# A change to a kernel

A Trainium2 kernel in Tile. Each change is traced through the code before it is run; then its result is given, and at the end why.

## The inputs

From the reference program:

~~~python
D_MODEL = 1024
BATCH = 1
SEQ = 256
DEPTH = 2
N_MIXERS = 2
A_CONFIGS = ((128, 1), (512, 4), (2048, 16))
A_GROUPS = len(A_CONFIGS)
A_HEADS = 16
A_HEAD_DIM = D_MODEL // A_HEADS
A_WIDTH = A_HEADS * A_HEAD_DIM
N_BUCKETS = 32
MAX_DISTANCE = 2048
B_HEADS = 4
B_DK = D_MODEL // 2 // B_HEADS
B_DV = D_MODEL // B_HEADS
B_QK = B_HEADS * B_DK
B_V = B_HEADS * B_DV
B_GATE_RANK = 16
B_TAU = 16.0
B_CHUNK = 64
B_IN = 2 * B_QK + B_V + B_GATE_RANK + B_V
D_FF = 2816
CONV_W = 3
EPS = 1e-6
NEG_INF = -1e30
N_A = (DEPTH + 1) // 2
N_B = DEPTH // 2
kernel_name = "hybrid_dilated_gla_convffn"
_drawn_inputs = setup_inputs
def setup_inputs(seed: int = 0) -> dict:
    key = jax.random.key(seed)
    ks = jax.random.split(key, 24)
    f32 = jnp.float32
    nrm = lambda k, shape, s: jax.random.normal(k, shape, f32) * s
    D = D_MODEL
    return {
        "x": nrm(ks[0], (BATCH, SEQ, D), 1.0),
        "c": nrm(ks[1], (BATCH, D), 1.0),
        "w_in_a": nrm(ks[2], (N_A, D, A_GROUPS * 3 * A_WIDTH), D ** -0.5),
        "w_out_a": nrm(ks[3], (N_A, A_WIDTH, D), A_WIDTH ** -0.5),
        "rel_bias": nrm(ks[4], (N_BUCKETS, A_GROUPS * A_HEADS), 0.5),
        "w_in_b": nrm(ks[5], (N_B, D, B_IN), D ** -0.5),
        "w_gate_b": nrm(ks[6], (N_B, B_GATE_RANK, B_QK), B_GATE_RANK ** -0.5),
        "b_gate_b": nrm(ks[7], (N_B, B_QK), 0.1),
        "gnorm_b": 1.0 + nrm(ks[8], (N_B, B_DV), 0.02),
        "w_out_b": nrm(ks[9], (N_B, B_V, D), B_V ** -0.5),
        "norm_mix": 1.0 + nrm(ks[10], (DEPTH, D), 0.02),
        "norm_ffn": 1.0 + nrm(ks[11], (DEPTH, D), 0.02),
        "w_ada": nrm(ks[12], (DEPTH, D, 6 * D), 0.5 * D ** -0.5),
        "b_ada": nrm(ks[13], (DEPTH, 6 * D), 0.02),
        "w_up": nrm(ks[14], (DEPTH, D, 2 * D_FF), D ** -0.5),
        "conv_w": nrm(ks[15], (DEPTH, CONV_W, 2 * D_FF), CONV_W ** -0.5),
        "conv_b": nrm(ks[16], (DEPTH, 2 * D_FF), 0.02),
        "w_down": nrm(ks[17], (DEPTH, D_FF, D), D_FF ** -0.5),
        "norm_final": 1.0 + nrm(ks[18], (D,), 0.02),
    }
def setup_inputs(seed=0):
    import zlib
    import numpy as np
    out = dict(_drawn_inputs(seed))
    spreads = {}
    factors = {'b_gate_b': 6.001,
     'gnorm_b': 8.0,
     'norm_mix': 6.756,
     'norm_ffn': 6.659,
     'conv_b': 6.834,
     'norm_final': 2.894}
    for name, (base, spread) in spreads.items():
        noise = np.random.default_rng([zlib.crc32(name.encode()), seed]).standard_normal(out[name].shape)
        drawn = base * np.exp(spread * noise) if base else spread * noise
        out[name] = __import__('jax').numpy.asarray(drawn.astype(out[name].dtype))
    for name, factor in factors.items():
        out[name] = (out[name] * factor).astype(out[name].dtype)
    return out
~~~

## The kernel

This version passes the check below. Parts that the changes do not touch are left out, as marked.

~~~python
import math
from contextlib import ExitStack, contextmanager
import numpy as np
import concourse.bass as bass
import concourse.tile as tile
from concourse import mybir
from concourse.masks import make_identity
from concourse._compat import with_exitstack
F32 = mybir.dt.float32
EXP_LN = "natural_log_exp_and_others"
F32R = mybir.dt.float32r
U32 = mybir.dt.uint32
AF = mybir.ActivationFunctionType
ALU = mybir.AluOpType
P = 128
D = 1024
T = 256
KT = D // P
E = 64
NPAIR = 8
NG = 3
FF = 2816
NFF = FF // P
NH_B = 4
CH = 64
EPS = 1e-6
NEG = -1e30
CONFIGS = ((128, 1), (512, 4), (2048, 16))
N_BUCKETS = 32
MAX_DISTANCE = 2048
ROWS = ((0, 512), (2, 128), (1, 128))
NROW = 768
KEYS = T + 2 * CH
C_BADA = 0
C_NMIX = C_BADA + 96
C_NFFN = C_NMIX + 16
C_NFIN = C_NFFN + 16
C_BG = C_NFIN + 8
C_GN = C_BG + 4
C_CW = C_GN + 2
C_CB = C_CW + 2 * 3 * 44
C_END = C_CB + 2 * 44
ADA_ORDER = [x for kt in range(KT) for x in ((0, kt), (1, kt))]
# ... lines 44 to 47 left out
def trunk(ctx: ExitStack, tc: tile.TileContext, I, out):
    nc = tc.nc
    PSUM = bass.MemoryType.PSUM
    const = ctx.enter_context(tc.tile_pool(name="const", bufs=1))
    state = ctx.enter_context(tc.tile_pool(name="state", bufs=1))
    wraw = ctx.enter_context(tc.tile_pool(name="wraw", bufs=4))
    wspl = ctx.enter_context(tc.tile_pool(name="wspl", bufs=3))
    tmp = ctx.enter_context(tc.tile_pool(name="tmp", bufs=3))
    psum = ctx.enter_context(tc.tile_pool(name="psum", bufs=2, space=PSUM))
    dram = ctx.enter_context(tc.tile_pool(name="dram", bufs=1, space=bass.MemoryType.DRAM))
    cycle = iter("pstspsts" * 1000)
    def bank(name="ps", tag=None):
        tag = tag or next(cycle)
        return psum.tile([P, 512], F32, tag=tag, name=name, bufs={"p": 2, "s": 4, "t": 2}[tag])
    mm = nc.tensor.matmul
    def exp_ln_after(last):
        with tc.issue_after(last.ins):
            nc.scalar.preload_act_table_set(EXP_LN)
    c_row = wspl.tile([P, 2048], F32, tag="whi", name="c_row")
    nc.scalar.dma_start(c_row[:1, :D], I["c"])
    x_all = state.tile([P, KT, T], F32, name="x_all")
    x = [x_all[:, kt, :] for kt in range(KT)]
    for i in range(2):
        nc.sync.dma_start(x_all[:, 4 * i : 4 * i + 4, :], I["xR"][:, 4 * i : 4 * i + 4, :])
    small = const.tile([P, C_END], F32, name="small")
    nc.scalar.dma_start(small[:, :C_CW], I["small"][:, :C_CW])
    tab = const.tile([33, 48], F32, name="tab")
    nc.scalar.dma_start(tab[:32, :], I["rel_bias"])
    nc.vector.memset(tab[32:33, :], 1.0)
    oh = wspl.tile([P, 2048], F32, tag="whi", name="oh")
    nc.scalar.dma_start(oh[:33, :NROW], I["onehot"])
    def col(at):
        return small[:, at : at + 1]
    ones_d = const.tile([P, P], F32, name="ones_d")
    nc.vector.memset(ones_d, 1.0 / D)
    eps = const.tile([P, 1], F32, name="eps")
    nc.vector.memset(eps, EPS)
    ident = const.tile([P, P], F32, name="ident")
    make_identity(nc, ident)
    one_b = const.tile([P, 32], F32, name="one_b")
    def scale_terms(sub):
        at = C_BADA + 24 * sub + 8
        b = small[:, at : at + 96].rearrange("p (l k) -> p l k", l=2)[:, :, 0:KT]
        g = small[:, (C_NMIX, C_NFFN)[sub] :][:, 0:16].rearrange("p (l k) -> p l k", l=2)
        return nc.vector.scalar_tensor_tensor(one_b[:, 16 * sub : 16 * sub + 16].rearrange("p (l k) -> p l k", l=2), b, 1.0, g,
                                              op0=ALU.add, op1=ALU.mult)
    c_bc = const.tile([P, D], F32, name="c_bc")
    for n in range(2):
        ps = bank("cb", "t")
        last_c = mm(ps, ones_d[:1, :], c_row[:1, 512 * n : 512 * n + 512], start=True, stop=True)
        silu = nc.scalar.activation(c_bc[:, 512 * n : 512 * n + 512], ps, AF.Silu, scale=float(D))
    mod = {}
    def ada_chunk(l, n, dmas=1):
        raw = wraw.tile([P, 2048], F32, tag="raw", name="ada_raw")
        for i in range(dmas):
            c = slice(2048 * i // dmas, 2048 * (i + 1) // dmas)
            nc.sync.dma_start(raw[:, c], I["w_ada"][l, n][:, c])
        for s in range(2):
            piece, kt = ADA_ORDER[2 * n + s]
            dot = tmp.tile([P, 1], F32, tag="dot", name="dot", bufs=4)
            w = raw[:, D * s : D * s + D]
            nc.vector.tensor_tensor_reduce(
                w, w, c_bc, op0=ALU.mult, op1=ALU.add, scale=1.0, scalar=0.0, accum_out=dot,
            )
            m = state.tile([P, 1], F32, tag=f"mod{l}{piece}{kt}", name="mod")
            b = col(C_BADA + 48 * l + 8 * piece + kt)
            if piece in (1, 4):
                g = col((C_NMIX if piece == 1 else C_NFFN) + 8 * l + kt)
                b1 = (16 if piece == 4 else 0) + 8 * l + kt
                last = nc.scalar.activation(m, dot, AF.Identity, scale=g, bias=one_b[:, b1 : b1 + 1])
            else:
                last = nc.scalar.activation(m, dot, AF.Identity, bias=b)
            mod[l, piece, kt] = m
        return last
    last_load, copied, last_lo = [None], [None], [None]
    def split(src, n, dmas=1, after=((), ()), late=(), low=()):
        raw = wraw.tile([P, 2048], F32, tag="raw", name="raw")
        for i in range(dmas):
            c = slice(n * i // dmas, n * (i + 1) // dmas)
            last_load[0] = nc.sync.dma_start(raw[:, c], src[:, c])
        hi = wspl.tile([P, 2048], F32R, tag="whi", name="whi")
        lo = wspl.tile([P, 2048], F32R, tag="wlo", name="wlo")
        for i in range(0, n, n // 2):
            c = slice(i, i + n // 2)
            with behind(*after[i > 0]):
                copied[0] = nc.scalar.copy(hi[:, c], raw[:, c])
        for i in range(0, n, n // 2):
            c = slice(i, i + n // 2)
            with behind(*(late if i else low)):
                last_lo[0] = nc.vector.tensor_tensor(lo[:, c], raw[:, c], hi[:, c].bitcast(F32), op=ALU.subtract)
        return hi, lo
    def mm3(ps, a, b, start, stop):
        mm(ps, a[0], b[0], start=start, stop=False)
        mm(ps, a[0], b[1], start=False, stop=False)
        return mm(ps, a[1], b[0], start=False, stop=stop)
    def hpart(name, dt, n=KT):
        return [state.tile([P, T], dt, tag=f"{name}{k}", name=name) for k in range(n)]
    norm_ops = []
    def rstd_of(squares, n=D, tag=None):
        ps = bank("ms", tag)
        for i, sq in enumerate(squares):
            a = mm(ps[:, :T], ones_d, sq, start=(i == 0), stop=(i == len(squares) - 1))
        ln = tmp.tile([P, T], F32, tag="ln", name="ln", bufs=2)
        nc.scalar.activation(ln, ps[:, :T], AF.Ln, bias=eps[:, 0:1], scale=D / n)
        r = tmp.tile([P, T], F32, tag="rstd", name="rstd", bufs=2)
        norm_ops[:] = a, nc.scalar.activation(r, ln, AF.Exp, scale=-0.5)
        return r
    sums = {}
    def add_square(kt):
        sq = tmp.tile([P, T], F32, tag="sq", name="sq")
        i = nc.scalar.activation(sq, x[kt], AF.Square)
        def add(part, other):
            acc = tmp.tile([P, T], F32, tag="sqacc", name="sqacc")
            last_sum[:] = [(nc.gpsimd if kt < 3 else nc.vector).tensor_tensor(acc, sums[part], other, op=ALU.add)]
            sums[part] = acc
        part = 2 if kt < 3 else kt // 7
        if kt in (0, 3, 7):
            sums[part] = sq
        else:
            add(part, sq)
        if kt == 5:
            add(0, sums[2])
            sixth[1:] = last_sum
        if kt < 6:
            squared[0] = i
    def shift(pool, columns):
        pad = pool.tile([P, columns], F32, tag=f"pad{len(pads)}", name="pad")
        pads.append(pad)
# ... lines 176 to 179 left out
    def by_residue(ap):
        return ap.rearrange("p (i r) -> p r i", r=4)
    def in_order(ap):
        return ap.rearrange("p (r i) -> p i r", r=4)
    def grouped(ap):
        return ap.rearrange("p (r i) -> p r i", r=4)
    def as_tokens(ap):
        return ap.rearrange("p (i r) -> p i r", r=4)
# ... lines 188 to 190 left out
    def behind(*those):
        with ExitStack() as st:
            for i in those:
                st.enter_context(tc.issue_after(i.ins))
            yield
    def normed(l, sub, r, kt):
        xr = tmp.tile([P, T], F32, tag="xr", name="xr")
        a, sh = mod[l, 3 * sub + 1, kt], mod[l, 3 * sub, kt]
        nc.vector.scalar_tensor_tensor(xr, x[kt], a[:, 0:1], r, op0=ALU.mult, op1=ALU.mult)
        hi, lo = h_hi[kt][:, :], h_lo[kt][:, :]
        i = nc.scalar.activation(hi, xr, AF.Identity, bias=sh[:, 0:1])
        j = nc.vector.scalar_tensor_tensor(
            lo, xr, sh[:, 0:1], hi.bitcast(F32), op0=ALU.add, op1=ALU.subtract
        )
        chain[kt] = chain[7] = i, j
        return h_hi[kt], h_lo[kt]
    def keep_warm(n):
        ps = bank("warm")
        for i in range(n):
            mm(ps[:, :P], ones_d, ones_d, start=True, stop=True)
    early_x = [state.tile([P, T + 16], F32, tag=f"ex{k}", name="early_x") for k in range(KT)]
    last_x, last_sum = [None, None], []
    def shift_columns(l, sub):
        with behind(*chain[7]):
            for kt in range(KT):
                nc.scalar.copy(early_x[kt][:, T : T + 1], mod[l, 3 * sub, kt])
    sixth = [None]
    def scale(l, sub, kt):
        i = nc.scalar.mul(early_x[kt][:, 0:T], x[kt], mod[l, 3 * sub + 1, kt][:, 0:1])
        if kt == 5:
            sixth[:1] = [i]
    def load_early(src):
        early = wraw.tile([P, 2048], F32, tag="raw", name="raw")
        nc.sync.dma_start(early[:, 0 : KT * P], src[:, 0 : KT * P])
        return early
    def all_normed(l, sub, tag, early):
        ps = bank("early", tag)
        def products(tiles):
            for kt in tiles:
                mm(ps[:, 0 : T + 1], early[:, P * kt : P * kt + P], early_x[kt][:, 0 : T + 1],
                   start=(kt == 0), stop=(kt == KT - 1))
        products(range(2))
        r = rstd_of([sums[0], sums[1]], tag="p")
        with behind(norm_ops[0]):
            products(range(2, KT))
        def whole(out):
            dot = tmp.tile([P, 1], F32, tag="dot", name="dot", bufs=4)
            nc.scalar.copy(dot, ps[:, T : T + 1])
            nc.vector.tensor_tensor(out, ps[:, 0:T], r, op=ALU.mult)
            nc.scalar.activation(out, out, AF.Identity, bias=dot[:, 0:1])
            return out
        return [normed(l, sub, r, kt) for kt in range(KT)], whole
    def residual(l, sub, kt, ps):
        g = mod[l, 3 * sub + 2, kt]
        with behind(*(last_sum if kt == 7 else ())):
            i = last_x[kt // 7] = nc.vector.scalar_tensor_tensor(x[kt], ps, g[:, 0:1], x[kt], op0=ALU.mult, op1=ALU.add)
        if kt < 6:
            squared[1] = i
    def parts(w, at, n=P):
        return w[0][:, at : at + n], w[1][:, at : at + n]
    rows_d = dram.tile([16, NROW], F32, name="rows_d")
    at_pool = tc.tile_pool(name="att", bufs=2)
    att = at_pool.__enter__()
    shift(att, 24)
    rows = att.tile([16, NROW], F32, tag="pt", name="rows")
    def load_bias(u):
        r, both = rows_d[:, :], []
        for hh in range(2):
            b = att.tile([P, KEYS + 2], F32, tag=f"bias{hh}", name="bias")
            at = r.offset + (2 * u + hh) * NROW
            for odd in range(2):
                own = slice(CH * odd, CH * odd + CH)
                nc.sync.dma_start(b[own, 2 * CH :], bass.AP(r.tensor, at + odd, [[4, CH], [1, T + 2]]))
                nc.sync.dma_start(b[own, 0 : 2 * CH].rearrange("p (g x) -> p g x", g=2),
                                  bass.AP(r.tensor, at + 512, [[1, CH], [P, 2], [1, CH]]))
            both.append(b[:, :])
        return both
    sq = wspl.tile([P, 2048], F32, tag="wlo", name="sq").rearrange("p (k t) -> p k t", k=KT)
    with behind(last_c):
        keep_warm(4)
    nc.vector.tensor_tensor(sq[:, 0:4, :], x_all[:, 0:4, :], x_all[:, 0:4, :], op=ALU.mult)
    with behind(silu):
        for i in (4, 6):
            last_sq = nc.scalar.activation(sq[:, i : i + 2, :], x_all[:, i : i + 2, :], AF.Square)
    for n in (0, 4):
        for m in (2, 1):
            last_add = nc.vector.tensor_tensor(sq[:, n : n + m, :], sq[:, n : n + m, :], sq[:, n + m : n + 2 * m, :], op=ALU.add)
        if n == 0:
            with behind(last_add):
                last_add = scale_terms(0)
    exp_ln_after(last_sq)
    r = rstd_of([sq[:, 0, :], sq[:, 4, :]])
    rows_ps, at = [], 0
    with behind(norm_ops[0]):
        keep_warm(3)
        for i, (g, n) in enumerate(ROWS):
            c = slice(at, at + n)
            ps = bank("rows", "tts"[i])[:16, 0:n]
            rows_ps.append((ps, c))
            mm(ps, tab[:, 16 * g : 16 * g + 16], oh[:33, c], start=True, stop=True)
            at += n
    first = norm_ops[1], last_add
    w0, h = [], []
    for kt in range(KT):
        with behind(*first):
            term = ada_chunk(0, kt, dmas=1 if kt else 2)
        h.append(normed(0, 0, r, kt))
        if kt:
            w0.append(split(I["w0"][kt], 15 * P))
        else:
            with behind(chain[0][1]):
                w0.append(split(I["w0"][kt], 15 * P, 2, after=((term,), (chain[0][0],))))
            with behind(copied[0]):
                for ps, c in rows_ps:
                    nc.scalar.copy(rows[:, c], ps)
            first = (last_lo[0],)
        if kt == 1:
            scale_terms(1)
    with tc.issue_after(last_load[0].ins):
        nc.sync.dma_start(rows_d, rows)
# ... lines 311 to 313 left out
    def next_ada():
        if rest:
            ada_chunk(*rest.pop(0))
    heads = [slice(E * hh, E * hh + E) for hh in range(2)]
    def scores(q, k):
        s = [bank("s", "s") for _ in range(4)]
        for h in range(2):
            n = T + 2 * h
            for i, (a, b) in enumerate(((0, 0), (1, 0), (0, 1))):
                for hh, e in enumerate(heads):
                    last = mm(s[2 * h + hh][:, 0:n], q[0][a][e, P * h : P * h + P], k[0][b][e, 0:n], start=(i == 0), stop=(i == 2))
        own_keys = [(h, g, hh, odd) for h in range(2) for g in (1, 2) for hh, odd in ((0, 0), (1, 1), (0, 1), (1, 0))]
        with behind(last):
            for h, g, hh, odd in own_keys:
                at = T + 2 * h + CH * (g - 1)
                e, to = heads[hh], slice(CH * odd, CH * odd + CH)
                own = slice(P * h + CH * odd, P * h + CH * odd + CH)
                last = mm(s[2 * h + hh][to, at : at + CH], q[g][e, own], k[g][e, own], start=True, stop=True)
        return s, last
    def probabilities(s, bias):
        m = tmp.tile([P, 16], F32, tag="m", name="m")
        normed_p = []
        prob = [att.tile([P, KEYS + 2], F32, tag="prob", name="prob", bufs=6) for _ in range(4)]
        for i in range(4):
            h, b = i // 2, bias[i % 2]
            n = KEYS + 2 * h
            back = bass.AP(b.tensor, b.offset + n - 1, [b.ap[0], [-1, n]])
            nc.vector.tensor_tensor_reduce(
                prob[i][:, 0:n], s[i][:, 0:n], back,
                op0=ALU.add, op1=ALU.max, scale=1.0, scalar=-3e38, accum_out=m[:, i : i + 1],
            )
        for h in range(2):
            rs, n = slice(2 * h, 2 * h + 2), KEYS + 2 * h
            nc.vector.tensor_scalar(m[:, 4:8][:, rs], m[:, 0:4][:, rs], -1.0, None, op0=ALU.mult)
            for i in (2 * h, 2 * h + 1):
                c = prob[i][:, 0:n]
                nc.scalar.activation(c, c, AF.Exp, bias=m[:, 4 + i : 5 + i], accum_out=m[:, 8 + i : 9 + i])
            nc.vector.reciprocal(m[:, 12:16][:, rs], m[:, 8:12][:, rs])
            for i in (2 * h, 2 * h + 1):
                f = m[:, 12 + i : 13 + i]
                pn = att.tile([P, KEYS], F32, tag="pn", name="pn", bufs=4)
                nc.vector.tensor_scalar(grouped(pn[:, 0:T]), by_residue(prob[i][:, 0:T]), f, None, op0=ALU.mult)
                nc.vector.tensor_scalar(pn[:, T:KEYS], prob[i][:, T + 2 * h : n], f, None, op0=ALU.mult)
                normed_p.append(pn)
        return normed_p, att.tile([P, 4, KEYS], F32, tag="pt", name="pt")
    def turn(tiles, normed_p, pt):
        for i in tiles:
            t = bank("t", "t")
            for j in range(3):
                c = slice(P * j, P * j + P)
                last = nc.tensor.transpose(t[:, c], normed_p[i][:, c], ident)
            (nc.vector.tensor_copy if i % 2 else nc.scalar.copy)(pt[:, i, :], t[:, 0:KEYS])
        return last
    def outputs(u, v, pt):
        po = bank("po", "t")
        for n in range(2):
            for hh, e in ((1, heads[1]), (0, heads[0])):
                mm(po[e, :T].rearrange("p (a b) -> p a b", a=2), v[n][:, e], pt[:, hh::2, P * n : P * n + P], start=(n == 0), stop=False)
        for r in range(4):
            for hh, e in enumerate(heads):
                at = P * (r % 2) + P + E * hh
                last = mm(po[e, CH * r : CH * r + CH], v[r // 2][:, at : at + E],
                   pt[:, r // 2 * 2 + hh, T + CH * (r % 2) : T + CH * (r % 2) + CH], start=False, stop=(r == 3))
        hi = att.tile([P, T], F32R, tag=f"ohi{u}", name="ohi", bufs=1)
        lo = att.tile([P, T], F32R, tag=f"olo{u}", name="olo", bufs=1)
        src, hv, lv = in_order(po[:, :T]), as_tokens(hi), as_tokens(lo)
        nc.scalar.copy(hv, src)
        nc.vector.tensor_tensor(lv, src, hv.bitcast(F32), op=ALU.subtract)
        o_hi.append(hi)
        o_lo.append(lo)
        return last
    last_q = [None]
    def evacuate(q, k, g, pq, pk):
        if g:
            last_q[0] = nc.scalar.mul(q[g], pq, 0.125)
            return nc.vector.tensor_copy(k[g], pk)
        qh, ql = q[0]
        nc.scalar.mul(qh, pq, 0.125)
        nc.vector.scalar_tensor_tensor(ql, pq, 0.125, qh.bitcast(F32), op0=ALU.mult, op1=ALU.subtract)
        pk = in_order(pk)
        kh, kl = (as_tokens(z[:, 0:T]) for z in k[0])
        nc.scalar.copy(kh, pk)
        return nc.vector.tensor_tensor(kl, pk, kh.bitcast(F32), op=ALU.subtract)
    def by_group(v, pv):
        copy = nc.scalar.copy
        top, low = slice(0, CH), slice(CH, P)
        copy(v[top, 0 : 2 * P], pv[top, 0 : 2 * P])
        copy(v[low, :].rearrange("p (g x) -> p g x", g=3)[:, ::2, :], pv[low, 0 : 3 * P].rearrange("p (g x) -> p g x", g=3)[:, ::2, :])
        copy(v[low, P : 2 * P], pv[top, 2 * P : 3 * P])
        copy(v[top, 2 * P : 3 * P], pv[low, P : 2 * P])
    def new_qk():
        q = [[att.tile([P, T], F32R, tag=f"q0{i}", name="q") for i in range(2)]]
        k = [[att.tile([P, T + 2], F32R, tag=f"k0{i}", name="k") for i in range(2)]]
        for z in k[0]:
            nc.gpsimd.memset(z[:, T:].bitcast(F32), 0.0)
        for g in (1, 2):
            q.append(att.tile([P, T], F32, tag=f"q{g}", name="q"))
            k.append(att.tile([P, T], F32, tag=f"k{g}", name="k"))
        return q, k
    def values(u, half, pv):
        with behind(*chain[7]):
            w = split(I["wv"][u - 1, half], 1536)
        for k4 in range(4):
            kt = 4 * half + k4
            wv = parts(w, 384 * k4, 384)
            for t in range(2):
                ht = [y[:, P * t : P * t + P] for y in h[kt]]
                end = mm3(pv[t][:, :384], ht, wv, kt == 0, kt == KT - 1)
        return end
    def queries(u, g, q, k, tag="p", after=()):
        w = split(I["wqk"][u - 2, g], 2048, after=(after, after))
        pqk = bank("pqk", tag)
        pq, pk = pqk[:, :T], pqk[:, T:]
        for kt in range(KT):
            s, e = kt == 0, kt == KT - 1
            mm3(pq, parts(w, 2 * P * kt), h[kt], s, False)
            end = mm3(pk, parts(w, 2 * P * kt + P), h[kt], False, e)
            if kt == 3:
                middle = end
        with behind(evacuate(q, k, g, pq, pk)):
            next_ada()
        return middle, end
    def by_groups(pv):
        v = [att.tile([P, NG * P], F32, tag=f"v{t}", name="v") for t in range(2)]
        for n in range(2):
            by_group(v[n], pv[n])
        return v
    def bias_of(u):
        with tc.issue_after(last_load[0].ins):
            return load_bias(u)
    b0 = [bank("pqk", tg) for tg in "ssspp"]
    pqk0 = [b[:, T * i : T * i + T] for b in b0[:3] for i in range(2)]
    pv = b0[3:]
    b1 = [bank("pqk", tg) for tg in "stt"]
    pqk1 = [b[:, T * i : T * i + T] for b in b1 for i in range(2)]
    for kt in range(KT):
        s, e = kt == 0, kt == KT - 1
        for i in range(2 * NG):
            mm3(pqk0[i], parts(w0[kt], P * i), h[kt], s and i % 2 == 0, e and i % 2 == 1)
        wv = parts(w0[kt], 6 * P, NG * P)
        for t in range(2):
            ht = [y[:, P * t : P * t + P] for y in h[kt]]
            mm3(pv[t][:, : NG * P], ht, wv, s, e)
        for i in range(2 * NG):
            mm3(pqk1[i], parts(w0[kt], 9 * P + P * i), h[kt], s and i % 2 == 0, e and i % 2 == 1)
    qk0, qk1 = new_qk(), new_qk()
    v = by_groups(pv)
    for qk, pqk, g in ((qk0, pqk0, 0), (qk1, pqk1, 0), (qk0, pqk0, 1), (qk0, pqk0, 2), (qk1, pqk1, 1), (qk1, pqk1, 2)):
        evacuate(*qk, g, pqk[2 * g], pqk[2 * g + 1])
    pv = [bank("pv", "p") for _ in range(2)]
    end = values(1, 0, pv)
    bias = bias_of(0)
    with behind(end):
        s, last = scores(*qk0)
    with behind(last):
        values(1, 1, pv)
    v0, v = v, by_groups(pv)
    before = probabilities(s, bias)
    qk = new_qk()
    with behind(last):
        end = queries(2, 0, *qk, tag="t", after=last_q)
    bias = bias_of(1)
    with behind(end[1]):
        turn((0, 1), *before)
        s, last = scores(*qk1)
    with behind(last):
        turn((2, 3), *before)
        outputs(0, v0, before[1])
    before = probabilities(s, bias)
    for u in range(2, NPAIR):
        if u > 2:
            bias = bias_of(u)
            qk = new_qk()
            with behind(last):
                queries(u, 0, *qk)
        middle, end = queries(u, 1, *qk)
        if u == 2:
            bias = bias_of(u)
            with tc.issue_after(last_load[0].ins):
                nc.sync.dma_start(x_all, I["xT"])
        with behind(middle):
            turn((0, 1), *before)
        with behind(end):
            turned = turn((2, 3), *before)
        queries(u, 2, *qk)
        pv = [bank("pv", "p") for _ in range(2)]
        end = values(u, 0, pv)
        if u < NPAIR - 1:
            end = values(u, 1, pv)
        with behind(end, turned):
            s, last = scores(*qk)
        with behind(last):
            last = outputs(u - 1, v, before[1])
        if u == NPAIR - 1:
            with behind(last):
                values(u, 1, pv)
        v = by_groups(pv)
        before = probabilities(s, bias)
    def between(n, kt):
        if (n, kt) == (0, 3):
            turn((0, 1), *before)
        elif (n, kt) == (0, 6):
            turn((2, 3), *before)
        elif (n, kt) == (1, 3):
            outputs(NPAIR - 1, v, before[1])
    def project(src, o_of, l, sub, between=None):
        ends = []
        shift_columns(l, 1)
        def tile_of(n):
            ps = [bank("py", ("sppt" if between else "ppst")[n])] * 2
            if n == 3:
                ps[1] = bank("py", "s")
            return split(src[n], 2048), ps
        def products(n, w, ps, order):
            for kt, i in order:
                with behind(*(ends[n - 2 :][:1] if (n, kt) == (2, 2) else ())):
                    e = mm3(ps[i][:, T * i : T * i + T], parts(w, 2 * P * kt + P * i), o_of(kt),
                            kt == 0 and (n == 3 or i == 0), kt == KT - 1 and (n == 3 or i == 1))
                if between and i == 1 and n < 2:
                    with behind(e):
                        between(n, kt)
            return e
        def leave(n, ps):
            for i in range(2):
                residual(l, sub, 2 * n + i, ps[i][:, T * i : T * i + T])
                add_square(2 * n + i)
                scale(l, 1, 2 * n + i)
        order = [(kt, i) for kt in range(KT) for i in range(2)]
        first = []
        if between:
            first = [tile_of(n) for n in range(2)]
            for n in range(2):
                products(n, *first[n], order[:-2])
        for n in range(4):
            w, ps = first[n] if n < len(first) else tile_of(n)
            if n == 3:
                order.sort(key=lambda x: x[1])
            ends.append(products(n, w, ps, order[-2:] if n < len(first) else order))
            if n == 3:
                early = load_early(I["w_up"][l, 0])
# ... lines 554 to 560 left out
    def ffn(l, early):
# ... lines 562 to 565 left out
        with tc.tile_pool(name=f"ffn{l}", bufs=2) as pool:
            shift(pool, 16)
            g_hi = [pool.tile([P, T], F32R, tag=f"ghi{i}", name="ghi", bufs=1) for i in range(NFF)]
            g_lo = [pool.tile([P, T], F32R, tag=f"glo{i}", name="glo", bufs=1) for i in range(NFF)]
            shift(pool, 8)
            level = {kt: [pool.tile([P, T], F32R, tag=f"lv{kt}{s}", name="lv", bufs=1) for s in range(2)] for kt in (6, 7)}
            for i in range(NFF):
# ... lines 573 to 577 left out
                if i == 0:
# ... lines 579 to 584 left out
                    with behind(*chain[5]):
                        pu = [whole(pool.tile([P, T], F32, tag="u", name="u")), pab[:, :T]]
# ... lines 587 to 598 left out
                for s in range(2):
                    f = i + NFF * s
                    cw = [col(C_CW + 132 * l + 44 * j + f) for j in range(3)]
                    r = pool.tile([P, T], F32, tag=f"r{s}", name="r")
# ... lines 603 to 609 left out
                sa = pool.tile([P, T], F32, tag="sa", name="sa")
                silu = nc.scalar.activation(sa, ab[0], AF.Silu)
                g32 = pool.tile([P, T], F32, tag="g32", name="g32")
# ... lines 613 to 643 left out
    gl_pool = tc.tile_pool(name="gla", bufs=1)
    gla = gl_pool.__enter__()
    def gt(shape, name, dt=F32, bufs=1, tag=None):
        return gla.tile(shape, dt, tag=tag or name, name=name, bufs=bufs)
# ... lines 648 to 652 left out
    PARTS = ((0, 1), (1, NH_B - 1))
# ... lines 654 to 665 left out
    def log_gates():
        with behind(*chain[5]):
            w_gl = split(I["w_glr"], 7 * 16 + P)
        ps = bank("glr", "t")
        for kt in range(KT):
            mm3(ps[:, :T], parts(w_gl, 16 * kt), h[kt], kt == 0, kt == KT - 1)
        glr = gt([16, T], "glr")
        glr_copy.append(nc.vector.tensor_copy(glr, ps[:16, :T]))
        shift(gla, 8)
        return [gates_of(*part, glr) for part in PARTS]
    def gates_of(first, n, glr):
        def new(name, tag, columns=n * T):
            return gt([P, columns], name, tag=f"{tag}{min(first, 1)}")
# ... lines 679 to 687 left out
        nc.scalar.activation(ea, ea, AF.Exp, scale=-1.0)
        nc.scalar.activation(ea, ea, AF.Ln, bias=1.0)
# ... lines 690 to 694 left out
        last = cs3[:, :, CH - 1 : CH]
# ... lines 696 to 699 left out
        nc.scalar.activation(e_d, dl, AF.Exp, scale=1.0 / 16)
        nc.scalar.activation(e_q, cs, AF.Exp, scale=-1.0 / 16)
        nc.scalar.activation(e_k, cs, AF.Exp, scale=1.0 / 16)
# ... lines 703 to 705 left out
    pv = [[bank("pv", tg) for _ in range(2)] for tg in "ps"]
# ... lines 707 to 742 left out
        part = min(hd, 1)
# ... lines 744 to 750 left out
        ps = bank("kdt", "t")
# ... lines 752 to 781 left out
    def output(hd, *state):
        normed_output(hd, products(hd, *state))
# ... lines 784 to 796 left out
    def normed_output(hd, po, after=()):
        sq = gt([P, 2 * T], "osq", bufs=1)
        nc.scalar.activation(sq, po, AF.Square)
        acc = gt([P, T], "oacc", bufs=1)
        nc.vector.tensor_tensor(acc, sq[:, 0:T], sq[:, T : 2 * T], op=ALU.add)
        with behind(*after):
            rr = rstd_of([acc], 256, "s")
        on = gt([P, 2, T], f"on{hd}")
        for et in range(2):
            nc.vector.scalar_tensor_tensor(on[:, et, :], po[:, T * et : T * et + T], col(C_GN + et), rr,
                                           op0=ALU.mult, op1=ALU.mult)
        o_n.append(on)
    r_g = []
    def level_tiles():
        tiles = []
        for tag in ("A0", "B0", "C0", "cs0"):
            tiles.append(gt([P, T], "lv", F32R, tag=tag))
            with behind(turned_keys[0]):
                nc.scalar.copy(tiles[-1], h[len(tiles) // 3][1 - len(tiles) % 2])
        return tiles[0:2], tiles[2:4]
# ... lines 817 to 820 left out
        for kt in range(KT):
# ... lines 822 to 868 left out
    ps = bank("ms")
    nc.vector.tensor_scalar(x[7], x[7], col(C_NFIN + 7), None, op0=ALU.mult)
    def turned(tiles):
        for kt in tiles:
            for t, own in enumerate(halves):
                i = nc.tensor.transpose(y_ps[t][kt // 4][:, P * (kt % 4) : P * (kt % 4) + P], x[kt][:, own], ident)
        return i
    def mean_square(parts):
        for part in parts:
            for t, own in enumerate(halves):
                i = mm(ps[:, 2 * t : 2 * t + 2], sums[part][:, own], ones_d[:, 0:2], start=(part == t == 0), stop=(part == t == 1))
        return i
    with behind(last_pd[0]):
        last = mean_square([0])
    with behind(last):
        last = turned(range(2))
    with behind(last):
        last = mean_square([1])
    with behind(last):
        turned(range(2, KT))
    ln = tmp.tile([P, 4], F32, tag="m", name="ln")
    nc.scalar.activation(ln, ps[:, 0:4], AF.Ln, bias=eps[:, 0:1])
    r = tmp.tile([P, 4], F32, tag="m", name="rstd")
    nc.scalar.activation(r, ln, AF.Exp, scale=-0.5)
    y = wspl.tile([P, 2048], F32, tag="whi", name="y")
    for half in range(2):
        for t, own in enumerate(halves):
            c = slice(512 * half, 512 * half + 512)
            d = y[:, D * t : D * t + D][:, c]
            if t:
                nc.vector.tensor_scalar(d, y_ps[t][half], r[:, 2:3], None, op0=ALU.mult)
            else:
                nc.scalar.mul(d, y_ps[t][half], r[:, 0:1])
            (nc.sync if t or not half else nc.scalar).dma_start(out[own, c], d)
def _bias_onehot():
    oh = np.zeros((33, NROW), np.float32)
    exact = N_BUCKETS // 2
    at = 0
    for g, size in ROWS:
        window, dilation = CONFIGS[g]
        dist = np.arange(512) - 255 if g == 0 else 4 * (np.arange(P) - 63)
        n = np.maximum(dist, exact).astype(np.float32)
        large = exact + (
            np.log(n / np.float32(exact)) / np.float32(math.log(MAX_DISTANCE / exact)) * np.float32(N_BUCKETS - exact)
        ).astype(np.int32)
        bucket = np.where(dist < exact, dist, np.minimum(large, N_BUCKETS - 1))
        ok = (dist >= 0) & (dist <= window) & (dist % dilation == 0) & (dist < T)
        for j in range(size):
            oh[bucket[j] if ok[j] else 32, at + j] = 1.0 if ok[j] else NEG
        at += size
    return oh
def _laid_out(a):
    A = {}
    def vec(v):
        return v.reshape(-1, P).T
    A["c"] = a["c"]
    A["small"] = np.concatenate(
        [vec(a[n]) for n in ("b_ada", "norm_mix", "norm_ffn", "norm_final", "b_gate_b", "gnorm_b", "conv_w", "conv_b")],
        axis=1,
    )
    xT = a["x"][0].T.reshape(KT, P, T).transpose(1, 0, 2)
    A["xT"], A["xR"] = xT, xT.reshape(P, KT, T // 4, 4).swapaxes(2, 3).reshape(P, KT, T)
    wa = a["w_ada"].reshape(2, D, 6, KT, P)
    wa = np.stack([wa[:, :, p, k, :] for p, k in ADA_ORDER], axis=1)
    A["w_ada"] = wa.reshape(2, 24, 2, D, P).transpose(0, 1, 4, 2, 3).reshape(2, 24, P, 2 * D)
    A["rel_bias"] = a["rel_bias"]
    A["onehot"] = _bias_onehot()
    w = a["w_in_a"][0].reshape(KT, P, NG, 3, NPAIR, P)
    qk = w[:, :, :, 0:2]
    A["w0"] = np.concatenate(
        [
            qk[:, :, :, :, 0].reshape(KT, P, 6 * P),
            w[:, :, :, 2, 0].reshape(KT, P, 3 * P),
            qk[:, :, :, :, 1].reshape(KT, P, 6 * P),
        ],
        axis=2,
    )
    A["wqk"] = qk[:, :, :, :, 2:].transpose(4, 2, 1, 0, 3, 5).reshape(6, NG, P, 2048)
    A["wv"] = w[:, :, :, 2, 1:].reshape(2, 4, P, NG, 7, P).transpose(4, 0, 2, 1, 3, 5).reshape(7, 2, P, 1536)
    def pairs(w):
        n = w.shape[1] // 256
        return w.reshape(KT, P, n, 256).transpose(2, 1, 0, 3).reshape(n, P, 2048)
    A["w_out_a"] = pairs(a["w_out_a"][0])
    A["w_out_b"] = pairs(a["w_out_b"][0])
    wu = a["w_up"].reshape(2, KT, P, 2, NFF, P)
    A["w_up"] = wu.transpose(0, 4, 2, 1, 3, 5).reshape(2, NFF, P, 2048).copy()
    A["w_up"][:, 0] = wu[..., 0, :].transpose(0, 2, 3, 1, 4).reshape(2, P, 2048)
    wd = a["w_down"].reshape(2, 2, 11, P, KT, P)
    A["w_down"] = wd.transpose(0, 4, 1, 3, 2, 5).reshape(2, KT, 2, P, 11 * P)
    wb = a["w_in_b"][0]
    wqk = wb[:, 0:1024].reshape(KT, P, 2, NH_B, P)
    A["w_qk_b"] = wqk.transpose(3, 1, 0, 2, 4).reshape(NH_B, P, 2048).copy()
    A["w_qk_b"][0] = wqk[:, :, :, 0].transpose(1, 2, 0, 3).reshape(P, 2048)
    A["w_v_b"] = wb[:, 1024:2048].reshape(4, 2, P, D).transpose(0, 2, 1, 3).reshape(4, P, 2 * D)
    A["w_glr"] = wb[:, 2048:2064].reshape(KT, P, 16).transpose(1, 0, 2).reshape(P, KT * 16)
    A["w_glr"] = np.pad(A["w_glr"], ((0, 0), (0, P - 16)))
    A["w_r_b"] = pairs(wb[:, 2064:])
    A["w_gate"] = a["w_gate_b"][0]
    s, t = np.arange(P)[:, None], np.arange(P)[None, :]
    A["causal"] = np.stack([(s // CH == t // CH) & (s <= t)] * 2, axis=1).astype(np.float32)
    return {k: np.ascontiguousarray(v) for k, v in A.items()}
def build(arrays):
    import concourse.bacc as bacc
    nc = bacc.Bacc("TRN2", target_bir_lowering=False, num_devices=1, dynamic_dma_scratch_size=4096)
    I = {
        k: nc.dram_tensor(f"in_{k}", v.shape, mybir.dt.from_np(v.dtype), kind="ExternalInput").ap()
        for k, v in arrays.items()
    }
    out = nc.dram_tensor("out_y", (T, D), F32, kind="ExternalOutput").ap()
    with tile.TileContext(nc, schedule_with_timeline_sim=True) as tc:
        trunk(tc, I, out)
    return nc
def kernel(**inputs):
    from concourse.bass_utils import run_bass_kernel_spmd
    arrays = _laid_out({k: np.asarray(v) for k, v in inputs.items()})
    nc = build(arrays)
    r = run_bass_kernel_spmd(nc, [{f"in_{k}": v for k, v in arrays.items()}], core_ids=[0])
    y = r.results[0]["out_y"]
    return np.ascontiguousarray(y.reshape(1, T, D))
~~~

## The check

Each version is built for the chip and then run in the instruction-level simulator with its race detector on. The run must end, and the outputs must be finite and agree with the reference within bounds. A version can fail by a data race, a semaphore race, a deadlock, NaN or inf, wrong values, a read of memory that it has not written, or a refusal by the build. The simulator fills memory that was never written with NaN and refuses most reads of bytes that still belong to an earlier tile. Tile gives a tile its slot at its first write; tiles of one tag take their slots in the order in which the code first writes them, while other ready work may be reordered; a deadlock over slots is found when the kernel is built.

## Change 1, to the kernel above

~~~diff
--- before.py
+++ after.py
@@ -65,6 +65,8 @@
             nc.scalar.preload_act_table_set(EXP_LN)
     c_row = wspl.tile([P, 2048], F32, tag="whi", name="c_row")
     nc.scalar.dma_start(c_row[:1, :D], I["c"])
+    c_col = const.tile([P, 2 * KT], F32, name="c_col")
+    nc.scalar.dma_start(c_col, I["c_col"])
     x_all = state.tile([P, KT, T], F32, name="x_all")
     x = [x_all[:, kt, :] for kt in range(KT)]
     for i in range(2):
@@ -91,24 +93,39 @@
         g = small[:, (C_NMIX, C_NFFN)[sub] :][:, 0:16].rearrange("p (l k) -> p l k", l=2)
         return nc.vector.scalar_tensor_tensor(one_b[:, 16 * sub : 16 * sub + 16].rearrange("p (l k) -> p l k", l=2), b, 1.0, g,
                                               op0=ALU.add, op1=ALU.mult)
+    def keep_warm(n):
+        ps = bank("warm")
+        for i in range(n):
+            mm(ps[:, :P], ones_d, ones_d, start=True, stop=True)
+    keep_warm(4)
     c_bc = const.tile([P, D], F32, name="c_bc")
     for n in range(2):
         ps = bank("cb", "t")
         last_c = mm(ps, ones_d[:1, :], c_row[:1, 512 * n : 512 * n + 512], start=True, stop=True)
         silu = nc.scalar.activation(c_bc[:, 512 * n : 512 * n + 512], ps, AF.Silu, scale=float(D))
+    silu_c = const.tile([P, 2 * KT], F32, name="silu_c")
+    silu = nc.scalar.activation(silu_c, c_col, AF.Silu)
     mod = {}
     def ada_chunk(l, n, dmas=1):
         raw = wraw.tile([P, 2048], F32, tag="raw", name="ada_raw")
         for i in range(dmas):
             c = slice(2048 * i // dmas, 2048 * (i + 1) // dmas)
             nc.sync.dma_start(raw[:, c], I["w_ada"][l, n][:, c])
+        if (l, n) == (0, 0):
+            ps = bank("mod", "t")
+            for i in range(2 * KT):
+                mm(ps[:, 2 * (i % 2) : 2 * (i % 2) + 2], raw[:, P * i : P * i + P], silu_c[:, i // 2 * 2 : i // 2 * 2 + 2],
+                   start=(i == 0), stop=(i == 2 * KT - 1))
         for s in range(2):
             piece, kt = ADA_ORDER[2 * n + s]
-            dot = tmp.tile([P, 1], F32, tag="dot", name="dot", bufs=4)
-            w = raw[:, D * s : D * s + D]
-            nc.vector.tensor_tensor_reduce(
-                w, w, c_bc, op0=ALU.mult, op1=ALU.add, scale=1.0, scalar=0.0, accum_out=dot,
-            )
+            if (l, n) == (0, 0):
+                dot = ps[:, 2 * s : 2 * s + 1]
+            else:
+                dot = tmp.tile([P, 1], F32, tag="dot", name="dot", bufs=4)
+                w = raw[:, D * s : D * s + D]
+                nc.vector.tensor_tensor_reduce(
+                    w, w, c_bc, op0=ALU.mult, op1=ALU.add, scale=1.0, scalar=0.0, accum_out=dot,
+                )
             m = state.tile([P, 1], F32, tag=f"mod{l}{piece}{kt}", name="mod")
             b = col(C_BADA + 48 * l + 8 * piece + kt)
             if piece in (1, 4):
@@ -204,10 +221,6 @@
         )
         chain[kt] = chain[7] = i, j
         return h_hi[kt], h_lo[kt]
-    def keep_warm(n):
-        ps = bank("warm")
-        for i in range(n):
-            mm(ps[:, :P], ones_d, ones_d, start=True, stop=True)
     early_x = [state.tile([P, T + 16], F32, tag=f"ex{k}", name="early_x") for k in range(KT)]
     last_x, last_sum = [None, None], []
     def shift_columns(l, sub):
@@ -272,14 +285,12 @@
     with behind(silu):
         for i in (4, 6):
             last_sq = nc.scalar.activation(sq[:, i : i + 2, :], x_all[:, i : i + 2, :], AF.Square)
-    for n in (0, 4):
-        for m in (2, 1):
-            last_add = nc.vector.tensor_tensor(sq[:, n : n + m, :], sq[:, n : n + m, :], sq[:, n + m : n + 2 * m, :], op=ALU.add)
-        if n == 0:
-            with behind(last_add):
-                last_add = scale_terms(0)
+    for m in (2, 1):
+        last_add = nc.vector.tensor_tensor(sq[:, 0:m, :], sq[:, 0:m, :], sq[:, m : 2 * m, :], op=ALU.add)
+    with behind(last_add):
+        scale_terms(0)
     exp_ln_after(last_sq)
-    r = rstd_of([sq[:, 0, :], sq[:, 4, :]])
+    r = rstd_of([sq[:, i, :] for i in (0, 4, 5, 6, 7)])
     rows_ps, at = [], 0
     with behind(norm_ops[0]):
         keep_warm(3)
@@ -289,11 +300,11 @@
             rows_ps.append((ps, c))
             mm(ps, tab[:, 16 * g : 16 * g + 16], oh[:33, c], start=True, stop=True)
             at += n
-    first = norm_ops[1], last_add
+    first = norm_ops[1:]
     w0, h = [], []
     for kt in range(KT):
         with behind(*first):
-            term = ada_chunk(0, kt, dmas=1 if kt else 2)
+            term = ada_chunk(0, kt, dmas=2 if kt < 2 else 1)
         h.append(normed(0, 0, r, kt))
         if kt:
             w0.append(split(I["w0"][kt], 15 * P))
@@ -330,9 +341,8 @@
                 own = slice(P * h + CH * odd, P * h + CH * odd + CH)
                 last = mm(s[2 * h + hh][to, at : at + CH], q[g][e, own], k[g][e, own], start=True, stop=True)
         return s, last
-    def probabilities(s, bias):
+    def maxima(s, bias):
         m = tmp.tile([P, 16], F32, tag="m", name="m")
-        normed_p = []
         prob = [att.tile([P, KEYS + 2], F32, tag="prob", name="prob", bufs=6) for _ in range(4)]
         for i in range(4):
             h, b = i // 2, bias[i % 2]
@@ -342,6 +352,9 @@
                 prob[i][:, 0:n], s[i][:, 0:n], back,
                 op0=ALU.add, op1=ALU.max, scale=1.0, scalar=-3e38, accum_out=m[:, i : i + 1],
             )
+        return prob, m
+    def probabilities(prob, m):
+        normed_p = []
         for h in range(2):
             rs, n = slice(2 * h, 2 * h + 2), KEYS + 2 * h
             nc.vector.tensor_scalar(m[:, 4:8][:, rs], m[:, 0:4][:, rs], -1.0, None, op0=ALU.mult)
@@ -358,7 +371,7 @@
         return normed_p, att.tile([P, 4, KEYS], F32, tag="pt", name="pt")
     def turn(tiles, normed_p, pt):
         for i in tiles:
-            t = bank("t", "t")
+            t = bank("t", "ttss"[i])
             for j in range(3):
                 c = slice(P * j, P * j + P)
                 last = nc.tensor.transpose(t[:, c], normed_p[i][:, c], ident)
@@ -394,8 +407,7 @@
         kh, kl = (as_tokens(z[:, 0:T]) for z in k[0])
         nc.scalar.copy(kh, pk)
         return nc.vector.tensor_tensor(kl, pk, kh.bitcast(F32), op=ALU.subtract)
-    def by_group(v, pv):
-        copy = nc.scalar.copy
+    def by_group(v, pv, copy):
         top, low = slice(0, CH), slice(CH, P)
         copy(v[top, 0 : 2 * P], pv[top, 0 : 2 * P])
         copy(v[low, :].rearrange("p (g x) -> p g x", g=3)[:, ::2, :], pv[low, 0 : 3 * P].rearrange("p (g x) -> p g x", g=3)[:, ::2, :])
@@ -433,10 +445,10 @@
         with behind(evacuate(q, k, g, pq, pk)):
             next_ada()
         return middle, end
-    def by_groups(pv):
+    def by_groups(pv, other=nc.scalar.copy):
         v = [att.tile([P, NG * P], F32, tag=f"v{t}", name="v") for t in range(2)]
         for n in range(2):
-            by_group(v[n], pv[n])
+            by_group(v[n], pv[n], (nc.scalar.copy, other)[n])
         return v
     def bias_of(u):
         with tc.issue_after(last_load[0].ins):
@@ -447,17 +459,17 @@
     b1 = [bank("pqk", tg) for tg in "stt"]
     pqk1 = [b[:, T * i : T * i + T] for b in b1 for i in range(2)]
     for kt in range(KT):
-        s, e = kt == 0, kt == KT - 1
-        for i in range(2 * NG):
-            mm3(pqk0[i], parts(w0[kt], P * i), h[kt], s and i % 2 == 0, e and i % 2 == 1)
-        wv = parts(w0[kt], 6 * P, NG * P)
-        for t in range(2):
-            ht = [y[:, P * t : P * t + P] for y in h[kt]]
-            mm3(pv[t][:, : NG * P], ht, wv, s, e)
-        for i in range(2 * NG):
-            mm3(pqk1[i], parts(w0[kt], 9 * P + P * i), h[kt], s and i % 2 == 0, e and i % 2 == 1)
+        whi, wlo = w0[kt]
+        hhi, hlo = h[kt]
+        for part, (w, y) in enumerate(((whi, hhi), (whi, hlo), (wlo, hhi))):
+            s, e = part == kt == 0, part == 2 and kt == KT - 1
+            for t in range(2):
+                mm(pv[t][:, : NG * P], y[:, P * t : P * t + P], w[:, 6 * P : 9 * P], start=s, stop=e)
+            for at, ps in ((0, pqk0), (9 * P, pqk1)):
+                for i in range(2 * NG):
+                    mm(ps[i], w[:, at + P * i : at + P * i + P], y, start=s and i % 2 == 0, stop=e and i % 2 == 1)
     qk0, qk1 = new_qk(), new_qk()
-    v = by_groups(pv)
+    v = by_groups(pv, nc.vector.tensor_copy)
     for qk, pqk, g in ((qk0, pqk0, 0), (qk1, pqk1, 0), (qk0, pqk0, 1), (qk0, pqk0, 2), (qk1, pqk1, 1), (qk1, pqk1, 2)):
         evacuate(*qk, g, pqk[2 * g], pqk[2 * g + 1])
     pv = [bank("pv", "p") for _ in range(2)]
@@ -468,25 +480,22 @@
     with behind(last):
         values(1, 1, pv)
     v0, v = v, by_groups(pv)
-    before = probabilities(s, bias)
+    before = probabilities(*maxima(s, bias))
     qk = new_qk()
     with behind(last):
         end = queries(2, 0, *qk, tag="t", after=last_q)
-    bias = bias_of(1)
+    bias1 = bias_of(1)
     with behind(end[1]):
-        turn((0, 1), *before)
         s, last = scores(*qk1)
-    with behind(last):
-        turn((2, 3), *before)
-        outputs(0, v0, before[1])
-    before = probabilities(s, bias)
+    raised = maxima(s, bias1)
     for u in range(2, NPAIR):
         if u > 2:
             bias = bias_of(u)
             qk = new_qk()
             with behind(last):
                 queries(u, 0, *qk)
-        middle, end = queries(u, 1, *qk)
+        with behind(last):
+            middle, end = queries(u, 1, *qk)
         if u == 2:
             bias = bias_of(u)
             with tc.issue_after(last_load[0].ins):
@@ -495,9 +504,18 @@
             turn((0, 1), *before)
         with behind(end):
             turned = turn((2, 3), *before)
-        queries(u, 2, *qk)
+        if u == 2:
+            turned_pt, before = before[1], probabilities(*raised)
+        middle, end = queries(u, 2, *qk)
+        if u == 2:
+            with behind(end):
+                outputs(0, v0, turned_pt)
+                turn((0, 1), *before)
         pv = [bank("pv", "p") for _ in range(2)]
         end = values(u, 0, pv)
+        if u == 2:
+            with behind(end):
+                turned = turn((2, 3), *before)
         if u < NPAIR - 1:
             end = values(u, 1, pv)
         with behind(end, turned):
@@ -508,7 +526,7 @@
             with behind(last):
                 values(u, 1, pv)
         v = by_groups(pv)
-        before = probabilities(s, bias)
+        before = probabilities(*maxima(s, bias))
     def between(n, kt):
         if (n, kt) == (0, 3):
             turn((0, 1), *before)
@@ -931,6 +949,8 @@
     wa = a["w_ada"].reshape(2, D, 6, KT, P)
     wa = np.stack([wa[:, :, p, k, :] for p, k in ADA_ORDER], axis=1)
     A["w_ada"] = wa.reshape(2, 24, 2, D, P).transpose(0, 1, 4, 2, 3).reshape(2, 24, P, 2 * D)
+    A["w_ada"][0, 0] = wa[0, :2].reshape(2, KT, P, P).transpose(2, 1, 0, 3).reshape(P, 2 * D)
+    A["c_col"] = np.repeat(vec(a["c"]), 2, axis=1)
     A["rel_bias"] = a["rel_bias"]
     A["onehot"] = _bias_onehot()
     w = a["w_in_a"][0].reshape(KT, P, NG, 3, NPAIR, P)
~~~

### Trace

1. Hunks in order.
- `c_col` [128,16] const tile, one DMA on the scalar queue.
- `keep_warm` moved up, one extra `keep_warm(4)` taking a `cycle` tag; `silu_c` [128,16]; the name `silu` is rebound.
- `ada_chunk(0,0)`: 16 matmuls into a "t" bank; `dot` becomes a PSUM column.
- Old `keep_warm` definition removed.
- Adds over `sq[:,4:8]` removed; `rstd_of` takes five squares.
- `first = norm_ops[1:]`; two DMAs for kt<2.
- `probabilities` split into `maxima` and `probabilities` (tags "m", "prob", "pn", "pt").
- `turn` takes banks "ttss"[i].
- `by_group(s)` takes a copy engine.
- Opening matmul loop reordered; first `v[1]` copied on VectorE.
- Pair 0/1 turns, `outputs(0)` and `probabilities(*raised)` moved into u == 2.
- Host: new `w_ada[0,0]` layout and `c_col`.

2. Layout of the new product. `wa[0,:2]` is [s, d, j]; reshape (s,kt,p,j), transpose(2,1,0,3) gives [p,kt,s,j]. So block i = 2kt+s of `raw` is W[d=128kt+p, j] for piece s. The rhs `silu_c[:, i//2*2 : +2]` holds columns 2kt, 2kt+1; `np.repeat(vec(c),2)` puts c[128kt+p] in both. Output columns 2s..2s+1. i=0: s=0, kt=0; i=7: s=1, kt=3, columns 6:8; i=15: s=1, kt=7, columns 14:16. The sum over d of W[d,j]·silu(c[d]) matches the old reduce. `vec` is defined at the top of `_laid_out`. `silu_c` is written by the activation before any matmul reads it, and Tile orders that read.

3. Two groups in one bank: does one `start` suffice? The Trainium skill, "PSUM — Partial Sum Buffer", says `first_mm` clears the bits of the whole bank on the written quadrants, and a later group on disjoint columns overwrites where the bit is clear. i=0 clears on all 128 partitions; i=1 overwrites columns 2:4; i=2.. accumulate. `dot = ps[:, 2s:2s+1]` is an fp32 PSUM input to ScalarE, with `scale=g` and bias in SBUF: legal.

4. Cycle shift. "pstspsts": warm0 p, warm1 s, ms t, warm3 s (before: p, s, t). Tags after this land one step later; each untagged bank seen here is written, read and released without needing another of its tag.

5. Early "t" sequence (2 slots): cb0, cb1, ms, rows0, rows1, mod. cb0/cb1 are freed by Silu. ms takes cb0's slot and is freed by `Ln`. rows0 and rows1 then hold both slots. Their only readers:
`with behind(copied[0]): for ps, c in rows_ps: nc.scalar.copy(rows[:, c], ps)`.
`mod` is first written after rows0 and rows1 in code order, so it needs one of them released.

6. What do those copies wait on? `behind(copied[0])` queues them on ScalarE after the last `nc.scalar.copy(hi[:, c], raw[:, c])` of the kt=0 `split`. That split has `after=((term,), (chain[0][0],))`: the first copy is behind `term`, the second behind `chain[0][0]`. `term` is the last activation of `ada_chunk(0,0)`, `nc.scalar.activation(m, dot, AF.Identity, scale=g, ...)`, which now reads `dot = ps[:, 2:3]` of the `mod` bank. `chain[0][0]` is the ScalarE activation writing `hi` from `xr`, which needs `mod[0,1,0]` and `mod[0,0,0]`. All are ScalarE instructions, so each `issue_after` edge applies.

7. Following the chain: `mod` matmul needs a "t" slot; the slot is freed by the copy of rows0 or rows1; the copy is behind `copied[0]`; `copied[0]` is behind `chain[0][0]`; that reads `mod[0,0,0]`, written from `dot`, written by the `mod` matmuls. This is a closed cycle if rows0 and rows1 both take "t".

8. Check the tags: `ps = bank("rows", "tts"[i])`, i=0 → t, i=1 → t, i=2 → s. `bank("mod", "t")` → t. `bufs={"p": 2, "s": 4, "t": 2}`. Tiles of one tag are first written in code order, so `mod` cannot take a slot before rows0 and rows1. The rows matmuls at the `rows_ps` loop come before the `for kt` loop that calls `ada_chunk(0,0)`. In the passing version no "t" tile was first written between the rows banks and their copies: `dot` came from VectorE into SBUF. The next "t" tiles were `b1`, whose matmuls the copies do not depend on. No other reader or release of the rows banks is printed, and the lines left out at 311 to 313 come after this loop. The cycle holds on every schedule, and a slot deadlock is found at build.

9. Squares: `sq[:,0]` sums kt 0..3 after m=2,1; tiles 4..7 are written by the two Square activations; five accumulating matmuls with start at i=0, stop at i=4 give the same mean. `first` holds only the ScalarE `Exp`; the dropped `last_add` was an ordering edge, and data dependences remain tracked.

10. Opening loop: `part == kt == 0` is true only at part 0, kt 0. For `pqk` banks i even starts, i odd overwrites cleared columns in the same trip, later parts accumulate. `pv` sums hhi·whi, hlo·whi, hhi·wlo: the same three terms as `mm3(ht, wv)`. VectorE copies of `v[1]` read `pv[1]` alone, one PSUM input each; the cross copies go between partitions 0:64 and 64:128, and the Trainium skill states no refusal for a single-input copy.

11. Attention reorder, briefly. "m" (3 slots): pair 0's is released after its `probabilities`, pair 1's in `raised` is the second live one. "prob" (6): four for pair 0 are freed by the `pn` writes; pair 1's third and fourth wait on those, which have free "pn" slots. "pn" (4): pair 1's writes wait on pair 0's turns, which precede them in code. "s": `scores(*qk1)` holds four until `maxima`; turns 2,3 then take two. "pt" (2): `rows`, pair 0, pair 1; pair 1's first write needs only `rows` gone. "v" (2 each): `v0` is read by `outputs(0)` before the next `by_groups`. `outputs` still appends u=0 before u=1. In `project`, "sppt" with `between` holds one "s" while turns 2,3 take two more of four. Bias slots: pair 2's load waits on pair 0's `maxima`. No cycle found here; `project`, `ffn` and the gate code are partly left out and are not judged.

12. Weighing. The one fault found is the "t" slot cycle of steps 5 to 8, certain on every schedule and met at build, before any simulated instruction. Numerics in steps 2, 3, 9 and 10 close. The forecast is a deadlock reported when the kernel is built.

Verdict before the run: it deadlocks (chance of passing: 6 in 100).

### Result

The version deadlocked.

~~~text
DeadlockException: Deadlock detected!
Tile k_916 (needed by I-918, InstMemset from kernel.py::420) is waiting for a slot of tag 'k00' of pool 'att' (bufs=2); all of that tag's slots are held by k_722, k_732.
Tile k_917 (needed by I-919, InstMemset from kernel.py::420) is waiting for a slot of tag 'k01' of pool 'att' (bufs=2); all of that tag's slots are held by k_723, k_733.
Tile ada_raw_242 (needed by I-243, InstDMACopy from kernel.py::113) is waiting for a slot of tag 'raw' of pool 'wraw' (bufs=4); all of that tag's slots are held by ada_raw_178, ada_raw_218, raw_206, raw_233.
Tile mod_181 (needed by I-182, InstMatmult from kernel.py::117) is waiting for a slot of tag 't' of pool 'psum' (bufs=2); all of that tag's slots are held by rows_172, rows_174.
If the tiles on a line above must be live at the same time, raise bufs= for their tag or give some of them another tag.
  line 1004, in kernel: nc = build(arrays)
  line 998, in build: with tile.TileContext(nc, schedule_with_timeline_sim=True) as tc:
~~~

## Trying a fix

Steps 5 to 8 found this fault. `mod_181` waits for a "t" slot held by `rows_172` and `rows_174`, whose copies wait on it. `ada_raw_242`, `k_916` and `k_917` stand behind that stop. A repair must take `mod` off "t"; "p" holds only the released first warm bank.

~~~diff
--- before.py
+++ after.py
@@ -113,5 +113,5 @@
             nc.sync.dma_start(raw[:, c], I["w_ada"][l, n][:, c])
         if (l, n) == (0, 0):
-            ps = bank("mod", "t")
+            ps = bank("mod", "p")
             for i in range(2 * KT):
                 mm(ps[:, 2 * (i % 2) : 2 * (i % 2) + 2], raw[:, P * i : P * i + P], silu_c[:, i // 2 * 2 : i // 2 * 2 + 2],
~~~

With `mod` on "p", its matmuls need neither rows bank, so both readers of `dot` can run, then `copied[0]`, then the copies of `rows_ps`. The two `pv` banks of the opening loop take "p" later and wait at most for those readers, which come before `h[0]`. PSUM use stays at eight banks. The remaining risk is the shifted `cycle` in left-out code and the reordered attention, which the first deadlock may have hidden. Chance of passing: 83 in 100.

The patched version passed the check.

The run confirms that with `mod` on "p" the build ends and the check passes; the patched version was not run on a chip. The patch cures the fault and gives up no part of the change. Taking one rows bank off "t" in `bank("rows", "tts"[i])` would also break the cycle, untried, so the sentence above that a repair must take `mod` off "t" is too strong. The shifted `cycle` and the reordered attention passed only together with the rest; neither was tested alone.

## Why change 1 failed

The deciding rule is the builder's. A tile gets its slot at its first write, and tiles of one tag are first written in code order, so `bank("mod", "t")` comes after both rows banks.

The rows lines also stand in the passing kernel. There `dot` came from `tensor_tensor_reduce` into SBUF and needed no bank, so the copies of the rows banks depended on no later "t" tile.

On a chip. The build stops while the instructions are being ordered, so no program exists and nothing reaches a chip.

The trace in hindsight. One detail is false: step 4 says each untagged bank is read, but the `keep_warm` banks are only written and have no reader; this does not touch the outcome. Steps 5 to 8 decided it.

The lines left out after the loop cannot weaken step 8: a bank is released only after all its readers, and the printed copies are among them. Step 10 closed the cross-partition VectorE copies on the absence of a rule. Steps 4 and 11 left unprinted code unjudged. The patched version keeps all of these and passes, which settles them for the build and the simulator. The trace named no second fault, and none showed.

To carry over. When a change moves a value into a new PSUM tile, list the tiles of that tag that hold slots at its first write. Follow their readers, `issue_after` edges included, to see whether at least one slot can be released without the new tile. The build deadlocks when all of that tag's slots are held and none can.
